# A change to a kernel

A Trainium2 kernel in raw Bass. Each change is traced through the code before it is run; then its result is given, and at the end why.

## The inputs

From the reference program:

~~~python
D_MODEL = 1024
BATCH = 1
SEQ = 512
DEPTH = 1
D_MIX = D_MODEL
DA_HEADS = 4
DA_HEAD_DIM = 64
DA_VAL_DIM = 2 * DA_HEAD_DIM
DA_QK = DA_HEADS * 2 * DA_HEAD_DIM
DA_WIDTH = DA_HEADS * DA_VAL_DIM
ML_HEADS = 4
ML_HEAD_DIM = (D_MIX - DA_WIDTH) // ML_HEADS
ML_WIDTH = ML_HEADS * ML_HEAD_DIM
ML_CONV = 4
ML_CHUNK = 64
IN_SPLITS = (DA_QK, DA_QK, DA_WIDTH, ML_WIDTH, ML_WIDTH, ML_WIDTH, ML_WIDTH, ML_HEADS, ML_HEADS)
N_IN = sum(IN_SPLITS)
MEM_LEN = 256
X_HEADS = 4
X_HEAD_DIM = D_MODEL // X_HEADS
N_GROUPS = 4
EXPERTS_PER_GROUP = 8
N_EXPERTS = N_GROUPS * EXPERTS_PER_GROUP
TOP_K = 2
D_EXPERT = 512
MOE_BLOCK = 128
Q_BLOCK = 128
ROPE_THETA = 10000.0
EPS = 1e-6
DEPTH_2 = 2
N_A = DEPTH_2 // 2
N_B = DEPTH_2 - N_A
CONV_CH = D_MODEL
CONV_W = 3
HEAD_DIM = 64
N_HEADS = D_MODEL // HEAD_DIM
N_KV_HEADS = 4
GROUP = N_HEADS // N_KV_HEADS
WINDOW = 128
BLOCK = 128
ROT_DIM = HEAD_DIM // 4
ROPE_THETA_2 = 500000.0
NEG_INF = -1e30
_drawn_inputs = setup_inputs
def setup_inputs(seed=0):
    out = dict(first_inputs(seed))
    for name, value in second_inputs(seed + 1).items():
        if name != "x":
            out[name + "_2"] = value
    return out
def setup_inputs(seed=0):
    import zlib
    import numpy as np
    out = dict(_drawn_inputs(seed))
    spreads = {}
    factors = {'ml_conv_b': 2.809,
     'ml_norm_g': 2.915,
     'norm_x_g': 4.585,
     'norm_mem_g': 5.724,
     'b_router_group': 3.744,
     'b_router_expert': 4.88,
     'ln_a_2': 2.677,
     'ln_kv_2': 8.0,
     'k_norm_2': 8.0,
     'ln_b_2': 8.0,
     'q_norm_2': 8.0,
     'sinks_2': 64.0}
    for name, (base, spread) in spreads.items():
        noise = np.random.default_rng([zlib.crc32(name.encode()), seed]).standard_normal(out[name].shape)
        drawn = base * np.exp(spread * noise) if base else spread * noise
        out[name] = jnp.asarray(drawn.astype(out[name].dtype))
    for name, factor in factors.items():
        out[name] = (out[name] * factor).astype(out[name].dtype)
    return out
~~~

## The kernel

This version passes the check below. Parts that the changes do not touch are left out, as marked.

~~~python
import math
from contextlib import ExitStack
import numpy as np
import concourse.bass as bass
from concourse import mybir
F32 = mybir.dt.float32
F32R = mybir.dt.float32r
BF16 = mybir.dt.bfloat16
I32 = mybir.dt.int32
U32 = mybir.dt.uint32
ALU = mybir.AluOpType
ACT = mybir.ActivationFunctionType
AX = mybir.AxisListType
P = 128
D = 1024
SEQ = 512
NT = SEQ // P
KD = D // P
MEM = 256
MT = MEM // P
HEADS = 4
# ... lines 22 to 38 left out
ROT = 16
CHUNK = 4096
HALF = CHUNK // 2
GATE_M = 36
CONST_COLS = [("ident", P), ("mask_qk", P), ("mask_kq", P), ("rot", P), ("before", P), ("ones", P),
              ("slot_row", P), ("item_row", ITEMS), ("tok_col", NT), ("band", 2 * P),
              ("cos2", NT * ROT // 2), ("sin2", NT * ROT // 2), ("half_col", 1)]
CONST_AT = {}
# ... lines 47 to 51 left out
def shape_constants():
    c = np.zeros((P, CONST_N), np.float32)
    def put(name, a):
        at, n = CONST_AT[name]
        c[:, at:at + n] = np.asarray(a, np.float32).reshape(P, n)
    i = np.arange(P)
    put("ident", np.eye(P))
# ... lines 59 to 76 left out
    rows = lambda a: a.reshape(NT, P, ROT // 2).transpose(1, 0, 2).reshape(P, -1)
    put("cos2", rows(np.cos(ang)))
    put("sin2", rows(np.sin(ang)))
# ... lines 80 to 87 left out
def first_plan():
# ... lines 89 to 140 left out
    closed = [what for what, _ in plan]
    opened = list(closed)
    early = [("wo", 0, t) for t in range(NT)]
    for what in early:
        opened.remove(what)
    at = opened.index(("y_t", 4))
    opened[at:at] = early
    late = [("wo", 1, t) for t in range(NT)]
    for what in late:
        opened.remove(what)
    at = opened.index(("mem_t", 0))
    opened[at:at] = [("skip", t) for t in range(NT)] + late
    return opened, closed, dict(plan)
def cross_out(i):
# ... lines 155 to 161 stand in the diff
            if half or name != "c":
# ... lines 163 to 169 stand in the diff
                opened.append(what)
                by[what] = engine
            if closes:
                closed.append(what)
    turned = lambda t: [("x5_t", t, b) for b in range(2)]
    uses("dve", [("wa", 0, t) for t in range(NT)], closes=False)
    for t in range(NT):
        uses("dve", [("wa", 1, t)], closes=False)
        closed += [("wa", 0, t), ("wa", 1, t)]
        if t >= 1:
            uses("dve", turned(t - 1))
    uses("act", [("kv", t) for t in range(NT - 1)], closes=False)
    uses("dve", turned(NT - 1))
    uses("act", [("kv", NT - 1)], closes=False)
    closed += [("kv", t) for t in range(NT)]
# ... lines 185 to 201 left out
    return opened, closed, by
# ... lines 203 to 206 left out
class Use:
    def __init__(self, n, what, by, filled, after, of_engine):
        self.what, self.bank, self.by, self.opened = what, n % 8, by, n
        self.filled = filled
        self.after = after
        self.emptied = of_engine
def number(opened, closed, by, base, act0, dve0):
    assert sorted(str(what) for what in opened if what[0] != "skip") == sorted(map(str, closed))
    count, emptied = {"act": act0, "dve": dve0}, {}
    for what in closed:
        count[by[what]] += 1
        emptied[what] = count[by[what]]
    filled = {what: base + n + 1 for n, what in enumerate(closed)}
    uses = {}
    for n, what in enumerate(opened):
        if what[0] == "skip":
            continue
        last = opened[n - 8] if n >= 8 else None
        if last and last[0] == "skip":
            last = opened[n - 16]
        after = (by[last], emptied[last]) if last else None
# ... lines 228 to 235 left out
def build(nc, a, out):
# ... lines 237 to 239 left out
    V, _, _ = number(*second_plan(), n1, act1, dve1)
    ctx = ExitStack()
    with ctx:
        def sb(name, cols, dt=F32, parts=P):
            return ctx.enter_context(nc.sbuf_tensor(name, [parts, cols], dt))
        sems = {}
        def sem(name):
            if name not in sems:
                sems[name] = ctx.enter_context(nc.semaphore(name))
            return sems[name]
# ... lines 250 to 256 left out
        X = sb("X", NT * D)
        XN = region("XN", NT * D)
        HT = region("HT", KD * SEQ)
# ... lines 260 to 264 left out
        E = region("E", NT * SEQ)
# ... lines 266 to 271 left out
        bank = [ctx.enter_context(nc.psum_tensor(f"bank{i}", [P, 512], F32)) for i in range(8)]
        xn_dram = nc.dram_tensor("xn_dram", (2 * SEQ, 512), F32).ap()
        y_dram = nc.dram_tensor("y_dram", (4 * SEQ, 512), F32).ap()
        def const(name, rows=P):
            at, n = CONST_AT[name]
            return cst[0:rows, at:at + n]
        ident = const("ident")
        taken = [0]
        def col(n):
            at = taken[0]
            taken[0] += n
            assert taken[0] <= 1504
            return small[:, at:at + n]
# ... lines 285 to 292 left out
        ss, ms, root, rstd = col(80), col(80), col(80), col(80)
# ... lines 294 to 298 left out
        def f3(t, shape, at=0):
            n = int(np.prod(shape))
            v = t[:, at:at + n]
# ... lines 302 to 304 left out
        x_rows, xn, hT = f3(X, (NT, D)), f3(XN, (NT, D)), f3(HT, (KD, SEQ))
        w_gates = E[:, 1024:1024 + 8 * KD].rearrange("p (k n) -> p k n", k=KD)
        w_gates_split = [f3(E, (KD, GATE_M), 1152 + KD * GATE_M * s) for s in range(2)]
        cosT, sinT = E[:, 0:SEQ], E[:, SEQ:2 * SEQ]
# ... lines 309 to 314 left out
        e_buf = f3(E, (2, 2, SEQ))
# ... lines 316 to 326 left out
        mem_rows = f3(A1, (MT, D))
# ... lines 328 to 330 left out
        xqT, xkT, xv_rows = f3(A0, (KD, SEQ)), f3(B2, (KD, MEM)), f3(B0, (MT, D))
        xe = f3(E, (4, MEM))
        xn2, spare2 = f3(A0, (NT, D)), f3(B1, (2, D))
# ... lines 334 to 336 left out
        xg = [E[:, 0:512], E[:, 512:1024], B0[:, 1536:2048]]
        y_sb = [E[:, 1024:1536], E[:, 1536:2048]]
# ... lines 339 to 354 left out
        bank_filled = sem("bank_filled")
# ... lines 356 to 358 left out
        def then_own(eng, ins, step, n):
            n[0] += 1
            ins.then_inc(step, 1)
# ... lines 362 to 372 left out
        of_group = f3(E, (NT, GROUPS, PER_GROUP), 1280)
        of_choice, of_choice8 = f3(E, (2, NT, EXPERTS), 1280), f3(E, (2 * NT, EXPERTS), 1280)
# ... lines 375 to 379 left out
        cnt, nov, ovend, ovbase, zero32 = (E[:, 1024 + EXPERTS * n:1024 + EXPERTS * (n + 1)] for n in range(5))
        cnt_steps = f3(E, (EXPERTS, TILES - 1), 1536)
        rk_steps = f3(E, (2 * NT, TILES - 1), 1760)
        over_cmp = E[0:1, 1280:1280 + (OVER + 1) * EXPERTS]
        over_row = E[0:1, 1900:1900 + OVER + 1]
        y_back = [f3(XN if t < 2 else A0, (2, D), 2048 * (t % 2)) for t in range(NT)]
        g_fin, g_a_row = B0[:, 0:D], B0[:, D:2 * D]
        x3g = [y_back[t][:, 1, :] for t in range(NT)]
        cbuf, zbuf = f3(B2, (4, SEQ)), f3(B0, (4, SEQ))
        vbuf = f3(B1, (4, SEQ + CONV2 - 1))
        cacc = f3(E, (4, SEQ))
        xn5, spare5 = f3(E, (2, D)), f3(B2, (2, D))
        k_rows, v_rows2 = f3(B0, (NT * WKV, WD)), f3(B0, (NT, WKV * WD), NT * WKV * WD)
        q_rows = f3(XN, (NT, D))
        sq_buf = f3(E, (4, SEQ))
# ... lines 395 to 397 left out
        wpT = f3(E, (2, 2, 4 * P))
# ... lines 399 to 404 left out
        def add_chunk(name, src, us, last, by_half=True):
# ... lines 406 to 410 left out
        for n, name in enumerate(("mq", "mk", "mv", "mo")):
# ... lines 412 to 423 left out
        for n in range(2):
            for f, name in ((1, "c"), (2, "u"), (3, "z"), (0, "b")):
                add_chunk(f"{name}{n}", w_cols(w_a, D * f + 512 * n), V, (name, 4 * n + 3), name != "c" or n > 0)
# ... lines 427 to 431 left out
        for n in range(2):
            add_chunk(f"zz{n}", w_cols(w_b, D + 512 * n), V, ("zz", 4 * n + 3), n == 0)
# ... lines 434 to 440 left out
        def quarter(g, high):
            at = HALF * (g % 2)
            return f3(ring[(2 if high else 0) + g // 2 % 2], (4, 512), at)
# ... lines 444 to 474 left out
        def _(sp):
            consts_loaded = sem("consts_loaded")
            for t in range(NT):
                sp.dma_start(x_rows[:, t, :], a["x"][0, P * t:P * t + P, :]).then_inc(sem(f"x_loaded{t}"), 16)
# ... lines 479 to 545 left out
            for t in range(NT):
                for c in range(2):
                    src = y_dram.rearrange("(h r) n -> r h n", h=2)[512 * c + P * t:512 * c + P * t + P]
                    sp.dma_start(y_back[t][:, c, :].rearrange("p (h n) -> p h n", h=2), src)\
                      .then_inc(sem(f"y_back{t}"), 16)
                if t == 1:
                    sp.dma_start(g_fin, a["norm_final_g"].partition_broadcast(P)).then_inc(sem("g_fin_loaded"), 16)
# ... lines 553 to 557 left out
            for t in range(NT):
                for n in range(2):
                    wait_emptied(sp, V["wb", n, t])
                    sp.dma_start(out[0, P * t:P * t + P, 512 * n:512 * n + 512],
                                 x_rows[:, t, 512 * n:512 * n + 512]).then_inc(sem("out_stored"), 16)
            sp.wait_ge(sem("out_stored"), 16 * 2 * NT)
        @block.gpsimd
        def _(pool):
            more = sem("more_loaded2")
# ... lines 567 to 587 left out
            for dst, src in loads[:early]:
                pool.dma_start(dst, src, allow_slow_non_contiguous=True).then_inc(more, 16)
# ... lines 590 to 593 left out
            for dst, src in loads[early:]:
                pool.dma_start(dst, src, allow_slow_non_contiguous=True).then_inc(more, 16)
# ... lines 596 to 610 left out
            for t in range(NT):
                pool.dma_start(x_rows[:, t, :], a["x"][0, P * t:P * t + P, :]).then_inc(sem("x_again"), 16)
# ... lines 613 to 634 left out
            def gather_rows(q, s="xg_loaded", at=None):
                at = idx_g[q] if at is None else at
# ... lines 637 to 678 left out
            pool.nop().then_inc(sem("rows_stored"), 1)
# ... lines 680 to 688 left out
        def _(pe):
            done = [0]
            def fill(us, *what):
                u = us[what]
                assert u.opened == done[0], what
                done[0] += 1
                if u.after:
                    pe.wait_ge(emptied[u.after[0]], u.after[1])
                return bank[u.bank]
            def spin(o, n):
                for _ in range(n):
                    pe.matmul(o[:, 0:2 * P], ident, cst[:, 0:2 * P], start=True, stop=True)
# ... lines 701 to 722 left out
            def gemm_by_half(name, us, fills, n, lhs, rhs, second_half=None):
                c = chunk_no[name]
                part = weights(c)
                outs = [fill(us, *f)[:, 0:n] for f in fills]
# ... lines 727 to 745 left out
            def turn(us, name, src, ready):
                for k in range(KD):
                    o = fill(us, name, k)
                    for t in range(NT):
                        if k == 0:
                            pe.wait_ge(ready, t + 1)
                        last = pe.transpose(o[:, P * t:P * t + P], src[:, t, k:D:KD], ident)
# ... lines 753 to 756 left out
            outs = [fill(U, "qk", j)[:, :] for j in range(HEADS)]
            for k in range(KD):
                wait_emptied(pe, U["x_t", k])
                pe.wait_ge(sem("dq_split"), k + 1)
                for j, o in enumerate(outs):
# ... lines 762 to 778 left out
            for i in range(16 + 3):
                if i < 16:
                    h, qb = divmod(i, NT)
                    n = P * (qb + 1)
                    for m in range(2):
                        o = fill(U, "ds", i, m)
                        pe.wait_ge(sem("qk_rotated"), 5 + h)
                        r = slice(64 * m, 64 * m + 64)
# ... lines 787 to 795 left out
                if 2 <= i < 18:
# ... lines 797 to 799 left out
                    for kb in range(j % NT + 1):
                        last = pe.transpose(o[:, P * kb:P * kb + P], e_buf[:, j % 2, 0, P * kb:P * kb + P], ident)
# ... lines 802 to 811 left out
            for v, src in enumerate((g_bb, g_ex)):
                for t in range(NT):
                    last = pe.transpose(o[:, 16 * v + 4 * t:16 * v + 4 * t + 4], src[:, P * t:P * t + P],
                                        ident[0:HEADS, 0:HEADS])
# ... lines 816 to 820 left out
            def turn_y(m):
                o = fill(U, "y_t", m)
                pe.wait_ge(sem("y_rows_ready"), m + 1)
                for t in range(NT):
                    src = o_rows[:, t, m, :] if m < 4 else hm_rows[:, t, m - 4, :]
                    last = pe.transpose(o[:, P * t:P * t + P], src, ident)
# ... lines 827 to 847 left out
            def out_half(outs, n, t, h):
                part = weights(chunk_no[f"wo{n}"])
                for k in range(4 * h, 4 * h + 4):
                    last = passes(outs[t], lambda k: (yT[:, k, P * t:P * t + P], lowT[:, k, P * t:P * t + P]), part, k,
                                  k == 0, k == KD - 1)
                return last
            outs = [[fill(U, "wo", 0, t)[:, :] for t in range(NT)]]
            wait_emptied(pe, U["y_t", 3])
            wait_split(pe, chunk_no["wo0"], 0)
            for t in range(NT):
# ... lines 858 to 860 left out
                last = out_half(outs[0], 0, t, 0)
            last.then_inc(first_half_read, 1)
            done[0] += NT
            outs.append([fill(U, "wo", 1, t)[:, :] for t in range(NT)])
            wait_split(pe, chunk_no["wo1"], 0)
            for t in range(NT):
                last = out_half(outs[1], 1, t, 0)
# ... lines 868 to 870 left out
            for t in range(NT):
                out_half(outs[0], 0, t, 1).then_inc(bank_filled, 1)
            for k in range(KD // 2):
                o = fill(U, "mem_t", k)
                pe.wait_ge(sem("memn_ready"), MT)
                for kk in range(2):
                    for t in range(MT):
                        last = pe.transpose(o[:, MEM * kk + P * t:MEM * kk + P * t + P],
                                            mem_rows[:, t, 2 * k + kk:D:KD], ident)
                last.then_inc(bank_filled, 1)
            wait_split(pe, chunk_no["wo1"], 1)
            for t in range(NT):
                out_half(outs[1], 1, t, 1).then_inc(bank_filled, 1)
# ... lines 884 to 893 left out
            for i in range(16 + 4):
# ... lines 895 to 899 left out
                if 2 <= i < 18:
# ... lines 901 to 903 left out
                    for kt in range(MT):
                        last = pe.transpose(o[:, P * kt:P * kt + P], xe[:, j % 4, P * kt:P * kt + P], ident)
# ... lines 906 to 915 left out
            def turn_x2(t):
                pe.wait_ge(sem("x2n_ready"), t + 1)
                for b in range(2):
                    o = fill(U, "x2_t", t, b)
                    for k in range(4):
                        last = pe.transpose(o[:, P * k:P * k + P], xn2[:, t, 4 * b + k:D:KD], ident)
# ... lines 922 to 938 left out
            spin(o, 5)
            pe.wait_ge(sem("chosen_ready"), 1)
            def counted(c0, table, s0, s1, first=False, last=False):
                return pe.matmul(o[:, c0:c0 + EXPERTS * (s1 - s0)], const(table),
                                 selb[:, s0:s1, :].rearrange("p t e -> p (t e)"), start=first, stop=last,
                                 skip_group_check=True)
            counted(EXPERTS, "ones", 0, 4, first=True)
# ... lines 946 to 951 left out
            spin(o, 12)
# ... lines 953 to 957 left out
            def turn_rows(q, b):
                for k in range(4):
                    last = pe.transpose(bank[b][:, P * k:P * k + P], xg[q][:, k:512:4], ident)
                return last
            def hidden(b, slot, ready, half_done=None):
                for n, (hf, k) in enumerate((hf, k) for hf in range(2) for k in range(4)):
                    if k == 0:
                        ready(hf)
                    for j in range(2):
                        w = as_expert(slot[j], j)[:, hf, 512 * k:512 * k + 512]
                        last = pe.matmul(bank[2 + b][64 * j:64 * j + 64, :], xgT[b][:, k, hf, :], w,
# ... lines 969 to 972 left out
            def turn_gated(b):
                for k in range(4):
                    last = pe.transpose(bank[4 + b][:, SLOTS * k:SLOTS * k + SLOTS], gg[b][0:SLOTS, k:512:4],
                                        ident[0:SLOTS, 0:SLOTS])
                return last
            def down(b, slot):
                w = as_expert(slot[2], 2).rearrange("p (k n) -> p k n", k=4)
                for k in range(4):
                    for hf in range(2):
                        last = pe.matmul(bank[6 + b][64 * hf:64 * hf + 64, :], gT[b][:, k, :],
# ... lines 983 to 1009 left out
            spin(bank[0], 8)
# ... lines 1011 to 1024 left out
            with pe.If(n > 0):
                with pe.Fori(0, OVER) as k:
                    pe.wait_ge(sem("ov_xg_loaded0"), 16 * k + 16)
                    turn_rows(0, 0).then_inc(sem("ov_xg_turned"), 1)
                    pe.wait_ge(sem("ov_xgT_ready"), k + 1)
                    hidden(0, over_slot,
                           lambda h: pe.wait_ge(sem("ov_w_loaded"), 48 * k + 48)).then_inc(sem("ov_h_done"), 1)
                    pe.wait_ge(sem("consts_loaded"), 32)
                    pe.wait_ge(sem("ov_g_ready"), k + 1)
                    turn_gated(0).then_inc(sem("ov_g_turned"), 1)
                    pe.wait_ge(sem("ov_gT_ready"), k + 1)
                    down(0, over_slot).then_inc(sem("ov_y_done"), 1)
# ... lines 1037 to 1059 stand in the diff
                        last = passes(o[:, at], lambda k: part(k, P * j, P * j + P),
# ... lines 1061 to 1068 stand in the diff
            def half_rows(o, part, hi, lo, t, h):
                for k in range(4 * h, 4 * h + 4):
                    last = passes(o, lambda k: (hi[:, k, P * t:P * t + P], lo[:, k, P * t:P * t + P]), part, k,
                                  k == 0, k == KD - 1)
                return last
            def turn_tile(t):
                pe.wait_ge(sem("x5n_ready"), t + 1)
                for b in range(2):
                    o = fill(V, "x5_t", t, b)
                    for k in range(4):
                        last = pe.transpose(o[:, P * k:P * k + P], xn5[:, t % 2, 4 * b + k:D:KD], ident)
                    last.then_inc(bank_filled, 1)
            wa = [weights(chunk_no[f"wa{n}"]) for n in range(2)]
            outs = [fill(V, "wa", 0, t)[:, :] for t in range(NT)]
            pe.wait_ge(sem("y2_low_ready"), 4)
            wait_split(pe, chunk_no["wa0"], 0)
            for t in range(NT):
                last = half_rows(outs[t], wa[0], yT, y2_lo, t, 0)
# ... lines 1087 to 1089 left out
            for t in range(NT):
                half_rows(outs[t], wa[0], yT, y2_lo, t, 1).then_inc(bank_filled, 1)
# ... lines 1092 to 1099 left out
            outs = []
            for t in range(NT):
                if t == NT - 1:
                    turn_tile(t)
                outs.append(fill(V, "kv", t)[:, :])
                wait_emptied(pe, V["x5_t", t, 1])
                last = half_rows(outs[t], kv, hT, lowT, t, 0)
            last.then_inc(first_half_read, 1)
            wait_split(pe, chunk_no["kv"], 1)
            for t in range(NT):
                half_rows(outs[t], kv, hT, lowT, t, 1).then_inc(bank_filled, 1)
# ... lines 1111 to 1114 left out
            for g in range(WKV):
                o = fill(V, "k_t", g)
                for t in range(NT):
                    last = pe.transpose(o[:, P * t:P * t + P], k_dup[:, t, P * g:P * g + P], ident)
                last.then_inc(bank_filled, 1)
            pe.wait_ge(sem("q2_ready"), 1)
            for p in range(8):
                o = fill(V, "q_t", p)
                for t in range(NT):
                    last = pe.transpose(o[:, P * t:P * t + P], q_rows[:, t, P * p:P * p + P], ident)
# ... lines 1125 to 1133 left out
            for i in range(16 + 4):
                if i < 16:
                    nb, g = divmod(i, WKV)
                    k0, n = (P * (nb - 1), 2 * P) if nb else (0, P)
                    outs = [fill(V, "ws", i, hh) for hh in range(2)]
                    mask = band16[:, 2 * P - n:].unsqueeze(1).to_broadcast([P, 2, n])
                    for hh in range(2):
                        pe.matmul(outs[hh][:, 0:2 * n].rearrange("p (r k) -> p r k", r=2), ident16, mask,
                                  start=True, stop=False, skip_group_check=True)
                    for pr in range(2):
                        for hh in range(2):
                            r = slice(64 * hh, 64 * hh + 64)
                            last = pe.matmul(outs[hh][:, n * pr:n * pr + n], q2T[r, 2 * g + pr, P * nb:P * nb + P],
# ... lines 1147 to 1153 left out
                if 3 <= i < 19:
# ... lines 1155 to 1157 left out
                    for kt in window_tiles(j):
                        o = fill(V, "wp", j, kt)
                        for q in range(4):
                            c0 = P * (kt - (nb == 0))
                            last = pe.transpose(o[:, P * q:P * q + P], wS[j][:, q, c0:c0 + P], ident)
                        last.then_inc(bank_filled, 1)
                if i >= 4:
# ... lines 1165 to 1170 left out
                    for n, kt in enumerate(kts):
# ... lines 1172 to 1182 left out
        def _(act):
            done = emptied["act"]
            def filled(u):
                act.wait_ge(bank_filled, u.filled)
                return bank[u.bank]
            summed = [0]
            def sums(src, t, c, out_=None):
                n = summed[0]
                summed[0] += 1
                if out_ is None:
                    act.wait_ge(sem("ss_ready"), n - 1)
                    out_ = E[:, D * (n % 2):D * (n % 2) + D]
                act.activation(out_, src[:, t, :], ACT.Square, accum_out=ss[:, c:c + 1]).then_inc(sem("ss_ready"), 1)
            def sums_of(row, c):
                sums(row.unsqueeze(1), 0, c)
# ... lines 1198 to 1227 left out
            for t in range(NT):
                act.wait_ge(sem(f"x_loaded{t}"), 16)
                sums(x_rows, t, t, xn[:, t, :])
# ... lines 1231 to 1258 left out
            for i in range(16 + 3):
                if i < 16 and i % 4 == 0:
                    high_parts(("mk", "mv", "mo", "wo0")[i // 4])
                if i < 16:
# ... lines 1263 to 1267 left out
                    for m in range(2):
                        c = 2 * (i % 2) + m
                        o = filled(U["ds", i, m])
                        act.activation(e_buf[:, i % 2, m, 0:n], o[:, 0:n], ACT.Exp, bias=neg[:, c:c + 1],
                                       scale=DA_DIM ** -0.5, accum_out=zsum[:, c:c + 1]).then_inc(done, 1)
# ... lines 1273 to 1275 left out
                    elif i >= 12:
                        o = filled(U["proj", i])
                        act.activation(moT[:, i - 12, :], o[:, :], ACT.Copy).then_inc(done, 1)
                if i >= 3:
# ... lines 1280 to 1284 left out
                    act.activation(o[:, 0:P], o[:, 0:P], ACT.Square, accum_out=ss[:, 32 + j:33 + j]).then_inc(done, 1)
# ... lines 1286 to 1294 left out
            for h in range(HEADS):
# ... lines 1296 to 1310 left out
                elif h == 1:
                    high_half("wo1", 0)
                elif h == 2:
# ... lines 1314 to 1338 left out
            for t in range(NT):
                wait_emptied(act, U["wo", 1, t])
                sums(x_rows, t, 8 + t)
# ... lines 1342 to 1363 left out
            for i in range(16 + 4):
                if i in (4, 8):
                    high_half("xw1", i // 8)
                if i < 16:
# ... lines 1368 to 1372 left out
                    act.activation(xe[:, i % 4, :], o[:, 0:MEM], ACT.Exp, bias=neg[:, c:c + 1],
                                   accum_out=zsum[:, c:c + 1]).then_inc(done, 1)
# ... lines 1375 to 1378 left out
            for t in range(NT + 1):
                if t < NT:
                    wait_emptied(act, U["xw", 1, t])
                    sums(x_rows, t, 12 + t, spare2[:, t % 2, :])
# ... lines 1383 to 1391 left out
            def silu(b):
                return act.activation(sil[b][SLOTS:P, :], bank[2 + b][0:SLOTS, :], ACT.Silu)
            def gated_cols(b):
                return act.activation(gT[b], bank[4 + b][:, 0:4 * SLOTS].rearrange("p (k s) -> p k s", k=4), ACT.Copy)
            def pair(i, first=False):
                for b in range(2):
                    e = 2 * i + b
                    act.wait_ge(h_done, e + 1)
                    if not first:
# ... lines 1401 to 1403 left out
                    if not first:
# ... lines 1405 to 1413 left out
                with act.Fori(0, OVER) as k:
                    act.wait_ge(sem("ov_h_done"), k + 1)
                    silu(0).then_inc(sem("ov_silu_ready"), 1)
                    act.wait_ge(sem("ov_g_turned"), k + 1)
                    gated_cols(0).then_inc(sem("ov_gT_ready"), 1)
                    act.wait_ge(sem("ov_stored"), 16 * k + 16)
            high_parts("c0", "u0")
            act.activation(root[:, 79:80], ms[:, 79:80], ACT.Sqrt)
# ... lines 1422 to 1427 stand in the diff
            def high_x4(t):
                for b in range(2):
                    o = filled(V["x4_t", t, b])
                    act.activation(r32(hT[:, 4 * b:4 * b + 4, P * t:P * t + P]),
                                   o[:, :].rearrange("p (k q) -> p k q", k=4), ACT.Copy).then_inc(sem("high_ready"), 1)
            square_x3(0)
            square_x3(1)
# ... lines 1435 to 1445 stand in the diff
            high_x4(2)
            high_x4(3)
            for t in range(NT):
                act.wait_ge(sem("x4n_ready"), t + 1)
                act.activation(x_rows[:, t, :], x3g[t], ACT.Copy, scale=rstd[:, 16 + 2 * t:17 + 2 * t])\
                   .then_inc(sem("x4_ready"), 1)
            for n in range(2):
                js = range(4 * n, 4 * n + 4)
# ... lines 1454 to 1474 left out
            for t in range(NT):
                wait_emptied(act, V["wa", 1, t])
                sums(x_rows, t, 24 + t, spare5[:, t % 2, :])
# ... lines 1478 to 1485 left out
            for t in range(NT):
# ... lines 1487 to 1490 left out
                act.activation(sq_buf[:, t, 0:256], o[:, 0:256], ACT.Square).then_inc(done, 1)
            roots(0, 16)
            for n in range(2):
                high_parts(("q1", "zz0")[n])
                for t in range(NT):
# ... lines 1496 to 1498 left out
                    act.activation(sq_buf[:, t, :], o[:, :], ACT.Square).then_inc(done, 1)
# ... lines 1500 to 1509 left out
            act.activation(root[:, 78:79], ident[:, 0:1], ACT.Exp)
# ... lines 1511 to 1523 left out
            for i in range(16 + 5):
                if i < 16:
# ... lines 1526 to 1532 left out
                    for hh in range(2):
                        o = filled(V["ws", i, hh])
                        for pr in range(2):
                            q = 2 * hh + pr
                            c = 8 * (i % 2) + q
                            last = act.activation(wS[i][:, q, :], o[:, n * pr:n * pr + n], ACT.Exp,
                                                  bias=neg[:, c:c + 1], scale=WD ** -0.5, accum_out=zsum[:, c:c + 1])
# ... lines 1540 to 1556 left out
        def _(dve):
            done = emptied["dve"]
            def filled(u):
                dve.wait_ge(bank_filled, u.filled)
                return bank[u.bank]
            def own(ins):
                then_own(dve, ins, dve_step, dve_n)
            ss_total, ms_total = [0], [0]
            def rstds(n_sums, spans):
                ss_total[0] += n_sums
                ms_total[0] += 1
                if n_sums:
                    dve.wait_ge(sem("ss_ready"), ss_total[0])
                for c0, c1, width in spans:
                    last = dve.tensor_scalar(ms[:, c0:c1], ss[:, c0:c1], 1.0 / width, EPS, ALU.mult, ALU.add)
# ... lines 1572 to 1574 left out
            def normalise(c0, ready):
                for t in range(NT):
                    dve.tensor_scalar(xn[:, t, :], x_rows[:, t, :], rstd[:, c0 + t:c0 + t + 1], None, ALU.mult)\
# ... lines 1578 to 1589 left out
            for t in range(NT):
                rstds(1, [(t, t + 1, D)])
                dve.tensor_scalar(xn[:, t, :], x_rows[:, t, :], rstd[:, t:t + 1], None, ALU.mult)\
# ... lines 1593 to 1596 left out
            for s in range(2):
                own(dve.tensor_scalar(r32(w_gates_split[s]), ident[:, 0:GATE_M].unsqueeze(1).to_broadcast([P, KD, GATE_M]),
                                      0.0, None, ALU.mult))
            for g in range(2):
                src, at = w_gates[:, :, 4 * g:4 * g + 4], slice(32 * g, 32 * g + 4)
                own(dve.tensor_copy(r32(w_gates_split[0][:, :, at]), src))
                last = dve.tensor_tensor(r32(w_gates_split[1][:, :, at]), src, r32_read(w_gates_split[0][:, :, at]), ALU.subtract)
# ... lines 1604 to 1606 left out
            for g, dst in enumerate((g_i, g_f)):
                rows = slice(32 * g, 32 * g + HEADS)
                last = dve.tensor_scalar(dst, o[rows, :], gate_b[rows, g:g + 1], None, ALU.add)
# ... lines 1610 to 1646 left out
            for i in range(16 + 2):
                if i < 16:
# ... lines 1649 to 1655 left out
                    for m in range(2):
                        last = dve.tensor_reduce(mx[:, c + m:c + m + 1], bank[U["ds", i, m].bank][:, 0:n], AX.X, ALU.max)
# ... lines 1658 to 1690 left out
            dve.tensor_scalar(ms[:, 32:48], ss[:, 32:48], 1.0 / P, EPS, ALU.mult, ALU.add).then_inc(sem("ms_ready"), 1)
# ... lines 1692 to 1718 left out
            def head_rows(h):
# ... lines 1720 to 1726 left out
                for qb in range(NT):
                    dve.tensor_scalar(hm_rows[:, qb, h, :], bank[U["mh", h, qb].bank][:, 0:P], recip[:, qb:qb + 1], None,
# ... lines 1729 to 1754 left out
            own(dve.tensor_scalar(ss[:, 48:64], mv[:, 1:32:2], float(P), None, ALU.mult))
# ... lines 1756 to 1771 left out
            rstds(MT, [(NT, NT + MT, D)])
# ... lines 1773 to 1775 left out
            def add_row(name, n, t):
                o = filled(U[name, n, t])
                v = x_rows[:, t, 512 * n:512 * n + 512]
                dve.tensor_tensor(v, o[:, :], v, ALU.add).then_inc(done, 1)
            dve.wait_ge(sem("x_again"), 16 * NT)
            for t in range(NT):
                add_row("wo", 0, t)
# ... lines 1783 to 1791 left out
            for t in range(NT):
                add_row("wo", 1, t)
            rstds(NT, [(8, 8 + NT, D)])
# ... lines 1795 to 1823 left out
            for t in range(NT):
                add_row("xw", 0, t)
# ... lines 1826 to 1828 left out
            for t in range(NT + 2):
                if t < NT:
                    add_row("xw", 1, t)
# ... lines 1832 to 1838 left out
                if t < NT:
                    rstds(1, [(12 + t, 13 + t, D)])
                    dve.tensor_scalar(xn2[:, t, :], x_rows[:, t, :], rstd[:, 12 + t:13 + t], None, ALU.mult)\
# ... lines 1842 to 1853 left out
            first, second = ea[:, 0:NT], ea[:, NT:2 * NT]
# ... lines 1855 to 1858 left out
            first_max(el, PER_GROUP, most_1, first, tmp_e)
            own(dve.tensor_tensor(tmp_e, columns(PER_GROUP), over(first, PER_GROUP), ALU.is_equal))
            own(dve.scalar_tensor_tensor(el, tmp_e, NEG, el, ALU.mult, ALU.add))
            first_max(el, PER_GROUP, most_2, second, tmp_e)
            for v in (first, second):
# ... lines 1864 to 1927 left out
            def rows_cols(b):
                g = g_xh.rearrange("p (h k) -> p k h", h=2).unsqueeze(3).to_broadcast([P, 4, 2, SLOTS])
                return dve.tensor_tensor(xgT[b], bank[b][:, :].rearrange("p (k h s) -> p k h s", k=4, h=2), g, ALU.mult)
            def gate_up(b):
                return dve.tensor_tensor(gg[b][0:SLOTS, :], sil[b][SLOTS:P, :], bank[2 + b][SLOTS:P, :], ALU.mult)
            def weigh(b, e):
                return dve.tensor_scalar(y_sb[b], bank[6 + b][:, :], tab_w[:, bass.ds(e, 1)], None, ALU.mult)
            def step_cols(i, b, first=False):
                e = 2 * i + b
                dve.wait_ge(sem("xg_turned"), e + 1)
                if not first:
                    dve.wait_ge(sem("h_done"), e - 1)
                rows_cols(b).then_inc(sem("xgT_ready"), 1)
            def step_gate(i, b, first=False):
                e = 2 * i + b
                dve.wait_ge(sem("silu_e_ready"), e + 1)
                if not first:
                    dve.wait_ge(sem("g_turned"), e - 1)
                gate_up(b).then_inc(sem("g_ready"), 1)
            def step_weigh(i, b, first=False):
                e = 2 * i + b
                dve.wait_ge(sem("y_done"), e + 1)
                if not first:
                    dve.wait_ge(sem(f"y_stored{b}"), 16 * i)
                weigh(b, e).then_inc(sem("y_ready"), 1)
            def pair(i, first, last, second=False):
                step_cols(i, 1, first)
                step_gate(i, 0, first)
                if not first:
# ... lines 1957 to 1959 left out
                step_gate(i, 1, first)
                step_weigh(i, 0, first)
# ... lines 1962 to 1988 left out
                    last = dve.tensor_tensor(r32(lo), lo, r32_read(hi), ALU.subtract)
                last.then_inc(w_split_dve, 1)
            def add_back(t):
                dve.wait_ge(sem(f"y_back{t}"), 32)
                own(dve.tensor_tensor(x_rows[:, t, :], x_rows[:, t, :], y_back[t][:, 0, :], ALU.add))
                dve.tensor_tensor(x_rows[:, t, :], x_rows[:, t, :], y_back[t][:, 1, :], ALU.add)\
                   .then_inc(sem("x3_ready"), 1)
            def scale_final(t):
# ... lines 1997 to 2005 stand in the diff
                   .then_inc(sem("ms_ready"), 1)
                ms_total[0] += 1
                dve.wait_ge(sem("root_ready"), ms_total[0])
                own(dve.reciprocal(rstd[:, c:c + 2], root[:, c:c + 2]))
                dve.wait_ge(sem("g_a_row_loaded"), 16)
                dve.wait_ge(sem("x3g_ready"), t + 1)
                dve.scalar_tensor_tensor(y_back[t][:, 0, :], x3g[t], rstd[:, c + 1:c + 2], g_a_row, ALU.mult, ALU.mult)\
                   .then_inc(sem("x4n_ready"), 1)
            def low_x4(t):
                for b in range(2):
                    o = filled(V["x4_t", t, b])
                    wait_high()
                    at = (slice(None), slice(4 * b, 4 * b + 4), slice(P * t, P * t + P))
                    dve.tensor_tensor(r32(lowT[at]), o[:, :].rearrange("p (k q) -> p k q", k=4), r32_read(hT[at]),
                                      ALU.subtract).then_inc(done, 1)
            summed = ss_total[0]
# ... lines 2022 to 2032 stand in the diff
            for n in range(2):
                js = range(4 * n, 4 * n + 4)
                for j in js:
                    v, acc = vbuf[:, j % 4, :], cacc[:, j % 4, :]
                    w = lambda tap: conv_w2[:, KD * tap + j:KD * tap + j + 1]
                    o = filled(V["u", j])
                    wait_emptied(dve, V["c", j])
                    dve.tensor_tensor(v[:, CONV2 - 1:], o[:, :], cbuf[:, j % 4, :], ALU.mult).then_inc(done, 1)
# ... lines 2041 to 2055 left out
            def low_tile(t):
                for b in range(2):
                    o = filled(V["x5_t", t, b])
                    wait_high()
                    at = (slice(None), slice(4 * b, 4 * b + 4), slice(P * t, P * t + P))
                    dve.tensor_tensor(r32(lowT[at]), o[:, :].rearrange("p (k q) -> p k q", k=4), r32_read(hT[at]),
                                      ALU.subtract).then_inc(done, 1)
            for t in range(NT):
                for n in range(2):
                    o = filled(V["wa", n, t])
                    v = x_rows[:, t, 512 * n:512 * n + 512]
                    dve.tensor_tensor(v, o[:, :], v, ALU.add).then_inc(done, 1)
                rstds(1, [(24 + t, 25 + t, D)])
                if t >= 2:
                    dve.wait_ge(bank_filled, V["x5_t", t - 2, 1].filled)
                dve.tensor_scalar(xn5[:, t % 2, :], x_rows[:, t, :], rstd[:, 24 + t:25 + t], None, ALU.mult)\
# ... lines 2072 to 2078 left out
            own(dve.tensor_copy(ident16, ident))
# ... lines 2080 to 2084 left out
            for t in range(NT):
                wait_emptied(dve, V["kv", t])
                dve.tensor_reduce(ss[:, WKV * t:WKV * t + WKV], sq_buf[:, t, 0:256].rearrange("p (g d) -> p g d", d=WD),
# ... lines 2088 to 2112 left out
            for n in range(2):
                for h in range(2):
                    low_half(("q1", "zz0")[n], h)
                for t in range(NT):
                    wait_emptied(dve, V["q", n, t])
                    c = 16 + WH * t + 8 * n
                    dve.tensor_reduce(ss[:, c:c + 8], sq_buf[:, t, :].rearrange("p (h d) -> p h d", d=WD), AX.X, ALU.add)\
# ... lines 2120 to 2124 left out
            rope(qh, WH, E)
            dve.nop().then_inc(sem("q2_ready"), 1)
# ... lines 2127 to 2138 left out
            def add_out(n, t):
                o = filled(V["wb", n, t])
                v = x_rows[:, t, 512 * n:512 * n + 512]
# ... lines 2142 to 2200 left out
def kernel(**inputs):
# ... lines 2202 to 2210 left out
    out = nc.dram_tensor("out_0", (1, SEQ, D), F32, kind="ExternalOutput").ap()
# ... lines 2212 to 2214 left out
~~~

## The check

Each version is built for the chip and then run in the instruction-level simulator with its race detector on. The run must end, and the outputs must be finite and agree with the reference within bounds. A version can fail by a data race, a semaphore race, a deadlock, NaN or inf, wrong values, a read of memory that it has not written, or a refusal by the build. The simulator fills memory that was never written with NaN and refuses most reads of bytes that still belong to an earlier tile. The race detector takes semaphore waits and drains, with what follows from them, as order. Queue order serves between TensorE's matmuls and transposes, except in the row-tile case below; on another engine it does not order a compute instruction's write after an earlier compute instruction's read, whatever the distance. It also counts as data races, when nothing orders them, two engines on one PSUM bank and 32-partition quadrant, reads included; two matmuls from different row tiles of one tiling mode into one bank and quadrant; and two Pool instructions in which different Q7 cores both read or both write the same 16 partitions, the cores being counted from each operand's start partition. A wait on an engine's compute instruction covers its earlier compute instructions. Most reads of SBUF or PSUM bytes last written under another tensor's name are refused, padding included.

## Change 1, to the kernel above

~~~diff
--- before.py
+++ after.py
@@ -155,7 +155,8 @@
     h, d = divmod(i - 2, NT)
     return (h - 1, d) if h >= 1 and d < 2 else None
 def second_plan():
-    first = [(("x4_t", t, b), "dve") for t in range(NT) for b in range(2)]
+    rows = lambda name, ts: [((name, t, b), "dve") for t in ts for b in range(2)]
+    first = rows("x4_t", (0, 1)) + rows("x3", (2, 3)) + rows("x4_t", (2, 3))
     plan = [(("c", j), "act") for j in range(4)]
     for half in range(2):
         for name, by in (("c", "act"), ("u", "dve"), ("z", "act"), ("b", "dve")):
@@ -163,7 +164,7 @@
                 plan += [((name, j), by) for j in range(4 * half, 4 * half + 4)]
     by = dict(first + plan)
     closed = [what for what, _ in first + plan]
-    opened = closed[0:4] + [("c", j) for j in range(4)] + closed[4:8] + closed[12:]
+    opened = closed[0:8] + [("c", j) for j in range(4)] + closed[8:12] + closed[16:]
     def uses(engine, whats, opens=True, closes=True):
         for what in whats:
             if opens:
@@ -1037,23 +1038,37 @@
                     pe.wait_ge(sem("ov_stored"), 16 * k + 16)
             pe.nop().then_inc(sem("pe_left_experts"), 1)
             done[0] = 0
-            def turn_x4(t):
-                for b in range(2):
-                    o = fill(V, "x4_t", t, b)
-                    if t == 0 and b == 0:
-                        pe.wait_ge(sem("x3_ready"), 1)
-                        spin(o, 9)
-                    pe.wait_ge(sem("x4n_ready"), t + 1)
+            def turn_x4(t, outs):
+                pe.wait_ge(sem("x4n_ready"), t + 1)
+                for b, o in enumerate(outs):
                     for k in range(4):
                         last = pe.transpose(o[:, P * k:P * k + P], y_back[t][:, 0, 4 * b + k:D:KD], ident)
                     last.then_inc(bank_filled, 1)
-            turn_x4(0)
-            turn_x4(1)
+            first_turned = [[fill(V, "x4_t", t, b) for b in range(2)] for t in range(2)]
+            summed_rows = {t: [fill(V, "x3", t, b) for b in range(2)] for t in (2, 3)}
+            def add_row(t, row, first=False, last=False):
+                for b, o in enumerate(summed_rows[t]):
+                    ins = pe.matmul(o[:, :], ident, row[:, 512 * b:512 * b + 512], start=first, stop=last)
+                return ins
+            def add_rows_back(t):
+                pe.wait_ge(sem(f"y_back{t}"), 32)
+                add_row(t, y_back[t][:, 0, :])
+                add_row(t, y_back[t][:, 1, :], last=True).then_inc(sem("x3_summed"), 1)
+            for t in (2, 3):
+                add_row(t, x_rows[:, t, :], first=True)
+            pe.wait_ge(sem("x3_ready"), 1)
+            spin(first_turned[0][0], 7)
+            add_rows_back(2)
+            turn_x4(0, first_turned[0])
+            add_rows_back(3)
+            turn_x4(1, first_turned[1])
+            pe.nop().then_inc(bank_filled, 4)
             outs = [fill(V, "c", j) for j in range(4)]
             part = chunk("c0")
-            spin(outs[0], 4)
+            spin(outs[0], 2)
             for h in range(2):
                 wait_emptied(pe, V["x4_t", 2 * h + 1, 1])
+                turned = [fill(V, "x4_t", t, b) for t in (2, 3) for b in range(2)] if h == 0 else []
                 at = slice(2 * P * h, 2 * P * h + 2 * P)
                 for j, o in enumerate(outs):
                     for k in range(KD):
@@ -1061,8 +1076,8 @@
                                       lambda k: (hT[:, k, at], lowT[:, k, at]), k, k == 0, k == KD - 1)
                     if h == 1:
                         last.then_inc(bank_filled, 1)
-                    elif j % 2 == 1:
-                        turn_x4(2 + j // 2)
+                    elif j in (1, 2):
+                        turn_x4(j + 1, turned[2 * j - 2:2 * j])
             for n in range(2):
                 for name in ("cuzb" if n else "uzb"):
                     to_cols(f"{name}{n}", V, [(name, 4 * n + m) for m in range(4)], hT, lowT)
@@ -1422,6 +1437,14 @@
             def square_x3(t):
                 act.wait_ge(sem("x3_ready"), t + 1)
                 sums(x_rows, t, 16 + t)
+            def square_x3_summed(t):
+                act.wait_ge(sem("x3_summed"), t - 1)
+                for b in range(2):
+                    n = summed[0]
+                    summed[0] += 1
+                    act.wait_ge(sem("ss_ready"), n - 1)
+                    act.activation(E[:, D * (n % 2):D * (n % 2) + 512], bank[V["x3", t, b].bank][:, :], ACT.Square,
+                                   accum_out=ss[:, 16 + t + 48 * b:17 + t + 48 * b]).then_inc(sem("ss_ready"), 1)
             def square_x3g(t):
                 act.wait_ge(sem("x3g_ready"), t + 1)
                 sums_of(x3g[t], 20 + t)
@@ -1435,11 +1458,11 @@
             for t in range(2):
                 square_x3g(t)
                 roots(16 + 2 * t, 18 + 2 * t)
+            square_x3_summed(2)
             high_x4(0)
             high_x4(1)
-            square_x3(2)
+            square_x3_summed(3)
             square_x3g(2)
-            square_x3(3)
             roots(20, 22)
             square_x3g(3)
             roots(22, 24)
@@ -1997,9 +2020,22 @@
                 dve.wait_ge(sem("g_fin_loaded"), 16)
                 dve.wait_ge(sem("x3_ready"), t + 1)
                 dve.tensor_tensor(x3g[t], x_rows[:, t, :], g_fin, ALU.mult).then_inc(sem("x3g_ready"), 1)
+            def scale_summed(t):
+                for b in range(2):
+                    o = filled(V["x3", t, b])
+                    at = slice(512 * b, 512 * b + 512)
+                    dve.wait_ge(sem("ss_ready"), summed + (5, 8)[t - 2] + b)
+                    last = dve.tensor_tensor(x3g[t][:, at], o[:, :], g_fin[:, at], ALU.mult)
+                    if b == 0:
+                        last.then_inc(done, 1)
+                own(last)
+                dve.nop().then_inc(done, 1)
+                dve.nop().then_inc(sem("x3g_ready"), 1)
             def normalise_x4(t):
                 c = 16 + 2 * t
-                dve.wait_ge(sem("ss_ready"), summed + (3, 4, 6, 8)[t])
+                dve.wait_ge(sem("ss_ready"), summed + (3, 4, 9, 10)[t])
+                if t >= 2:
+                    own(dve.tensor_tensor(ss[:, 16 + t:17 + t], ss[:, 16 + t:17 + t], ss[:, 64 + t:65 + t], ALU.add))
                 own(dve.tensor_scalar(ms[:, c:c + 1], ss[:, 16 + t:17 + t], 1.0 / D, EPS, ALU.mult, ALU.add))
                 own(dve.tensor_scalar(ms[:, c + 1:c + 2], ss[:, 20 + t:21 + t], 1.0 / D, None, ALU.mult))
                 dve.scalar_tensor_tensor(ms[:, c + 1:c + 2], ms[:, c:c + 1], EPS, ms[:, c + 1:c + 2], ALU.mult, ALU.add)\
@@ -2022,11 +2058,11 @@
             for h in range(2):
                 low_half("c0", h)
             for step, t in ((add_back, 0), (add_back, 1), (scale_final, 0), (scale_final, 1), (normalise_x4, 0),
-                            (normalise_x4, 1), (add_back, 2), (low_x4, 0), (low_x4, 1), (scale_final, 2),
-                            (add_back, 3), (normalise_x4, 2), (scale_final, 3), (normalise_x4, 3), (low_x4, 2),
+                            (normalise_x4, 1), (low_x4, 0), (low_x4, 1), (scale_summed, 2),
+                            (scale_summed, 3), (normalise_x4, 2), (normalise_x4, 3), (low_x4, 2),
                             (low_x4, 3)):
                 step(t)
-            ss_total[0] += 2 * NT
+            ss_total[0] += 2 * NT + 2
             own(dve.memset(vbuf[:, :, 0:CONV2 - 1], 0.0))
             for h in range(2):
                 low_half("u0", h)
~~~

### Trace

1. Hunks in order.
- `second_plan`: adds four bank uses `("x3", 2..3, b)` owned by `dve`, and changes the `opened` order.
- PE: `turn_x4` takes its banks as an argument. `add_row` and `add_rows_back` sum x and the two y rows of tiles 2 and 3 in PSUM. Adds semaphore `x3_summed` and a `pe.nop()` adding 4 to `bank_filled`; spins are shortened.
- ACT: `square_x3_summed` squares the banks into E and into ss columns 18, 19, 66, 67; the call order changes.
- DVE: `scale_summed` replaces `add_back` and `scale_final` for tiles 2 and 3. `normalise_x4` waits on new counts and adds two ss columns. `ss_total` grows by 2*NT+2.

2. Plan numbering. `first` has 12 entries: x4_t(0,·), x4_t(1,·), x3(2,·), x3(3,·), x4_t(2,·), x4_t(3,·). `opened` takes the first eight, then c0..c3, then x4_t(2,·) and (3,·), then `closed[16:]`, which skips exactly c0..c3 at 12..15. The sorted lists agree, so the assertion in `number` holds. Banks: x4_t(0) 0,1; x4_t(1) 2,3; x3(2) 4,5; x3(3) 6,7; c0..c3 0..3; x4_t(2) 4,5; x4_t(3) 6,7. PE calls `fill` in that order, so `assert u.opened == done[0]` holds.

3. Counts of `bank_filled`, from the base: x4_t(0) gives 1,2; x4_t(1) gives 3,4; the nop raises it to 8, which is x3's 5..8; then 9..12 for x4_t(2),(3), and 13..16 for c. All match `closed`. DVE `done`: low_x4(0),(1) give 4; each `scale_summed` adds one on its b=0 instruction and one on a nop, reaching 6 and 8; low_x4(2),(3) reach 12. These match `emptied`.

4. Can the nop fire before the last transposes finish? The Trainium skill (PSUM) says a nop's increment waits only for dispatch of earlier instructions. On a chip that could let the count pass 3 or 4 early. The check as worded counts a wait on an engine's instruction as covering its earlier ones, so the detector would see order. Whether the simulator's nop runs ahead is not printed; this remains a weak suspicion. The x3 data has a separate signal, `x3_summed`, on the last matmul itself. The increment of 4 on a nop also sits beside the overview's rule of 1 for compute semaphores; no printed line shows it refused.

5. ss counts on ACT, relative to `summed`: square_x3(0) 1, (1) 2, square_x3g(0) 3, (1) 4, x3_summed(2) 5,6, x3_summed(3) 7,8, square_x3g(2) 9, square_x3g(3) 10. DVE `scale_summed(2)` waits 5 and 6: right. `scale_summed(3)` waits 8 and 9, while the squares of its banks are 7 and 8. Is the 9 a deadlock? Count 9 needs `x3g_ready >= 3`, raised at the end of `scale_summed(2)`, earlier on DVE; ACT needs nothing from `scale_summed(3)` before it. The wait is later than needed but reachable. ACT's and DVE's reads of one bank are therefore ordered. `normalise_x4` waits 3, 4, 9, 10: right, and the total of 10 equals 2*NT+2.

6. The ss columns: b=0 goes to 18 and 19, b=1 to 66 and 67; `normalise_x4` adds 64+t to 16+t, the same columns, with `own` before the next read. `x3g` sums use 22 and 23. E: each square waits `n - 1`, so the half used two squares ago is free; it writes 512 of 1024 columns.

7. SBUF hazards. `scale_summed` writes `x3g[t]`, which is `y_back[t][:, 1, :]`, just read by PE. DVE waits for ss, ACT waited for `x3_summed >= t - 1` (1, then 2), and that sits on the final matmul: closed. `normalise_x4` writes `y_back[t][:, 0, :]` after the same chain. PE waits `y_back{t}` at 32, both loads. ACT's later copy into `x_rows` also follows `x3_summed`. `x3_ready` now stops at 2; printed waiters need at most 2, since tiles 2 and 3 no longer call `square_x3` or `scale_final`.

8. Operands and accumulation. Output is `[P, 512]` fp32, one bank; lhsT `ident` and the rows are fp32; contraction 128. Four groups are open at once, but each in its own bank, so a `start` clears only its own bits. The spin into bank 0 touches none of them. The sum is x + y0 + y1 through an identity: right. `tensor_tensor` takes one PSUM and one SBUF input: legal.

9. Deadlock. PE fills c0..c3 after low_x4(1), which needs `high_x4(1)`; ACT reaches that after `square_x3_summed(2)`, fed by `add_rows_back(2)` earlier on PE. PE then waits for x3(3,1) emptied, reached in step 5. `turn_x4(2)` waits `x4n_ready` 3, which does not need c0. No cycle.

10. First writes into banks 4..7. The uses numbered below 8 have `after = None`, so `fill` gives no wait. Formerly n=4..7 were c0..c3, written after `turn_x4(0)` and `(1)` had waited `x4n_ready`, well past the experts on DVE. Now `for t in (2, 3): add_row(t, x_rows[:, t, :], first=True)` stands before `pe.wait_ge(sem("x3_ready"), 1)`. Who last read those banks?
- Banks 4,5: `gated_cols` on ACT produces `gT`, which `down` needs before it writes 6+b. That order covers ACT's reads.
- Banks 6,7: `down(b)` writes them and DVE's `weigh` reads `bank[6 + b]` after `y_done >= e + 1`. For e=31 this reader runs after PE's last `down`, and its `y_ready` goes toward the stores.

11. Is that last read ordered before `add_row(3, ..)` by anything else? If `n > 0`, the overflow loop makes PE wait `ov_stored`, whose data comes from a later DVE weigh, so the earlier reads are covered. If the branch is not taken, the printed PE lines from the `If` to `add_row` hold only `pe.nop()` on `pe_left_experts` and `fill` without a wait. Lines 1011 to 1024, with the end of the pair loop, are left out; a wait on `y_ready` there would close it, and so would a taken overflow branch. The overflow code itself needs no such wait, because `ov_g_ready` already follows the weighs on DVE.

12. Correction to the weight of step 10: bank 6 may also be exposed, since the weigh of e=30 is tied to PE's last `down(1)` by no printed wait. The Trainium skill calls two engines on one bank and quadrant a collision, and the detector counts it even where timing usually separates them.

13. Ranking. Arithmetic, counts, scratch and deadlock close. The remaining places are the nop increment (step 4) and the early write of banks 6 and 7 against DVE's last `weigh` (steps 10 to 12). The latter is met first, and printed lines order it only through the overflow branch. The forecast is a data race on a PSUM bank, with real doubt because the end of the expert loop is unseen and the branch depends on data.

Verdict before the run: it fails with a data race (chance of passing: 46 in 100).

### Result

The version failed with a semaphore race.

~~~text
SemaphoreRace: PE (I-4289) increments semaphore 103:bank_filled from 260 to 264 and is not ordered after Activation (I-7402)'s wait for it >= 257, which can be met by PE (I-4270) (incremented it to 257) and also by this update: on hardware the wait may pass after either.
~~~

## Trying a fix

Step 4 found this. The message's PE (I-4289) is `pe.nop().then_inc(bank_filled, 4)`, 260 to 264; I-4270 raised 257 for `x4_t(0,0)`, awaited by Activation (I-7402). A repair can order the nop after the transposes counted to 260; a PE wait there supplies it.

~~~diff
--- before.py
+++ after.py
@@ -1063,4 +1063,5 @@
             add_rows_back(3)
             turn_x4(1, first_turned[1])
+            pe.wait_ge(bank_filled, V["x4_t", 1, 1].filled)
             pe.nop().then_inc(bank_filled, 4)
             outs = [fill(V, "c", j) for j in range(4)]
~~~

The wait for 260 puts the nop after every increment that the waits for 257 to 260 count. Those come from transposes already issued, so it cannot deadlock, and later counts stay unchanged. The DVE nops in `scale_summed` follow `own`, which likely waits. The doubt left is a hidden PSUM race of the early `add_row` against the last `weigh`, since the end of the expert loop is left out. Passing is more likely than not. Chance of passing: 77 in 100.

The patched version passed the check.

The run confirms that the wait for 260 removes the semaphore race and that no second fault appears in the check; the patched version was not run on a chip. The patch cures the fault. The order that it adds is one that PE needs next in any case: the `fill` calls for `c` wait for the same four banks to be emptied. That `own` waits was a guess at left-out lines. `scale_summed(3)` still waits for 8 and 9 where 7 and 8 serve.

## Why change 1 failed

The deciding rule is on the Trainium skill's PSUM page: a nop belongs to the sequencer, which waits only for earlier instructions to be dispatched, so its increment may fire while transposes are in flight. Before the change, every printed raise of `bank_filled` in this stretch sat on a transpose or matmul, and those complete in program order. For a wait for at least a count, an increment that it did not count is safe when it is ordered after the wait, or after the increments that the wait counted. The nop was ordered after neither; the patch gives it the second order, which is one repair and not the only one. By that page a chip would be exposed too: ACT could copy a bank still being written.

The trace in hindsight. Step 4 held the fault and let it go. It quoted the nop rule, then set against it that the check "counts a wait on an engine's instruction as covering its earlier ones". That was applied to a sequencer instruction without testing it. Step 3 already had the numbers: on the base, an early 4 meets all four x4_t waits, not only "3 or 4". The separate signal `x3_summed` protects the x3 banks, but does nothing for the `high_x4` waits.

Step 4's doubt about an increment of 4 on a nop did not come true: the patched version keeps it and passed.

Steps 10 to 13 ranked first a race on banks 6 and 7 from `add_row(t, x_rows[:, t, :], first=True)`. The patched version keeps that line in the same place and was not refused, so the forecast race was not found there. Which left-out lines order those accesses is not shown. Step 5's reading of the `ss_ready` waits stands: 8 and 9 are late by one, without a deadlock.

To carry over. When a nop's increment joins a counter that engine instructions before it also raise, add it to the count before those instructions complete and see which waits it could meet. Where it could meet one and is not already ordered after that wait, make the engine wait for its own count before the nop, or put the increment on the last producing instruction.
